# A change to a kernel

A Trainium2 kernel in raw Bass. Each change is traced through the code before it is run; then its result is given, and at the end why.

## The inputs

From the reference program:

~~~python
D_MODEL = 1024
BATCH = 1
SEQ = 256
DEPTH = 2
N_A = DEPTH // 2
N_B = DEPTH - N_A
N_META = 16
A_EXPAND = 128
A_HEADS = D_MODEL // A_EXPAND
A_DV = D_MODEL // A_HEADS
A_CHUNK = 64
B_HEADS = 16
B_HDIM = D_MODEL // B_HEADS
Q_BLOCK = 128
FG_BIAS_INIT = 2.0
D_FF = ((8 * D_MODEL // 3 + 63) // 64) * 64
CONV_W = 3
EPS = 1e-6
N_MIXERS = 2
N_GDN_LAYERS = (DEPTH + N_MIXERS - 1) // N_MIXERS
N_MLA_LAYERS = DEPTH // N_MIXERS
GDN_HEADS = 8
GDN_HEAD_DIM = 128
GDN_KEY_DIM = GDN_HEADS * GDN_HEAD_DIM
GDN_VALUE_DIM = GDN_HEADS * GDN_HEAD_DIM
GDN_CONV = 4
GDN_CHUNK = 64
GDN_IN = 2 * GDN_KEY_DIM + 2 * GDN_VALUE_DIM + 2 * GDN_HEADS
MLA_HEADS = 8
MLA_NOPE = 128
MLA_ROPE = 64
MLA_V = 128
MLA_Q_RANK = 384
MLA_KV_RANK = 256
MLA_IN = MLA_Q_RANK + MLA_KV_RANK + MLA_ROPE
ROPE_THETA = 10000.0
D_FF_2 = ((8 * D_MODEL + 3 * 256 - 1) // (3 * 256)) * 256
N_MOD = 6
_drawn_inputs = setup_inputs
def setup_inputs(seed=0):
    out = dict(first_inputs(seed))
    for name, value in second_inputs(seed + 1).items():
        if name != "x":
            out[name + "_2"] = value
    return out
def setup_inputs(seed=0):
    import zlib
    import numpy as np
    out = dict(_drawn_inputs(seed))
    spreads = {}
    factors = {'ada_b_2': 4.253,
     'norm_mix_g_2': 7.288,
     'norm_ffn_g_2': 5.751,
     'gdn_norm_g_2': 8.0,
     'mla_q_norm_g_2': 8.0,
     'mla_kv_norm_g_2': 8.0,
     'mla_w_uq_2': 2.704}
    for name, (base, spread) in spreads.items():
        noise = np.random.default_rng([zlib.crc32(name.encode()), seed]).standard_normal(out[name].shape)
        drawn = base * np.exp(spread * noise) if base else spread * noise
        out[name] = __import__('jax').numpy.asarray(drawn.astype(out[name].dtype))
    for name, factor in factors.items():
        out[name] = (out[name] * factor).astype(out[name].dtype)
    return out
~~~

## The kernel

This version passes the check below. Parts that the changes do not touch are left out, as marked.

~~~python
from contextlib import ExitStack
import concourse.bass as bass
from concourse import mybir
F32 = mybir.dt.float32
F32R = mybir.dt.float32r
ALU = mybir.AluOpType
ACT = mybir.ActivationFunctionType
AX = mybir.AxisListType
P = 128
D = 1024
KD = D // P
META = 16
SEQ = 256
T1 = META + SEQ
HEADS = 8
# ... lines 16 to 19 left out
EPS = 1e-6
NEG = -1e30
SLOTS = 4
LEAD = 3
# ... lines 24 to 43 stand in the diff
          + [(f"fox_{part}{g}", 1, 16) for g in range(4) for part in "kv"]
          + [("b_out", 4, 16), ("up1", 22, 16), ("down1", 16, 11)]
          + [("gdn_ab", 1, 8)] + [(f"gdn_{x}{g}", 1, 16) for x in "kqvg" for g in range(4)]
          + [("gdn_out", 4, 16), ("gu0", 22, 16), ("dn0", 16, 11)]
          + [("mla_in", 3, 16), ("uq", 3, 12), ("ukv", 4, 8), ("mla_out", 4, 16), ("gu1", 22, 16), ("dn1", 16, 11)])
SOURCE = {"fox_gate": ("fg", 0)}
for _g in range(4):
    SOURCE |= {f"a_{x}{_g}": ("a_in", 4 * i + _g) for i, x in enumerate("qfvg")}
    SOURCE |= {f"gdn_{x}{_g}": ("gdn_qkv", 4 * i + _g) for i, x in enumerate("qkv")} | {f"gdn_g{_g}": ("gdn_gate", _g)}
# ... lines 53 to 60 left out
class Signal:
    def __init__(self, ctx, nc, name):
        self.sem = ctx.enter_context(nc.semaphore(name))
        self.base = 0
    def at(self, n):
        return self.base + n
    def passed(self, n):
        self.base += n
def fused_model(nc, w, params_d, consts_d, hT_d, c_d, pos_d, out_d):
    with ExitStack() as ctx:
# ... lines 71 to 77 stand in the diff
        work = sbuf(ctx, "work", [P, KD, T1])
        mod = sbuf(ctx, "mod", [P, 2, 6, KD])
        modf = mod[:, :, :, :].rearrange("p l s k -> p (l s k)")
        mod_sum = sbuf(ctx, "mod_sum", [P, 2, 2])
        c_row = sbuf(ctx, "c_row", [P, D])
        raw = sbuf(ctx, "raw", [P, SLOTS, ITEM])
        w_hi = sbuf(ctx, "w_hi", [P, SLOTS, ITEM], F32R)
        w_lo = sbuf(ctx, "w_lo", [P, SLOTS, ITEM], F32R)
        bank = [ctx.enter_context(nc.psum_tensor(f"bank{i}", [P, 512], F32)) for i in range(8)]
        sigs = {}
        def sig(name):
            if name not in sigs:
                sigs[name] = Signal(ctx, nc, name)
            return sigs[name]
        def par(name, i=0, n=1, p0=0, p1=P):
            if isinstance(i, int):
                return params[p0:p1, PCOL[name] + i:PCOL[name] + i + n]
            return params[p0:p1, bass.ds(i + PCOL[name], n)]
        def con(name, c0=0, n=None, p0=0, p1=P):
            n = dict(CONSTS)[name] - c0 if n is None else n
            return consts[p0:p1, CCOL[name] + c0:CCOL[name] + c0 + n]
        ident, ones = con("ident"), con("ones")
        raw_loaded = [ctx.enter_context(nc.semaphore(f"raw_loaded{s}")) for s in range(SLOTS)]
# ... lines 101 to 104 left out
        starts, at = {}, 0
# ... lines 106 to 128 left out
        def load(sp, name, r, s):
            first, n, blocks = starts[name]
            if not isinstance(r, int) or r >= SLOTS:
                sp.wait_ge(lo_split.sem, r - (SLOTS - 1))
            source, at = SOURCE.get(name, (name, 0))
            sp.dma_start(raw[:, s, 0:blocks * P], w[source][r - first + at, :, :]).then_inc(raw_loaded[s], 16)
        mod_w = w["ada"]
        mod_loaded = [ctx.enter_context(nc.semaphore(f"mod_loaded{s}")) for s in range(2)]
        mod_used = sig("mod_used")
        mod_made = sig("mod_made")
        def mod_load(sp, room, a, s):
            sp.dma_start(room[:, s, :, :], mod_w[a, :, :].rearrange("p (t k) -> p t k", t=2)).then_inc(mod_loaded[s], 16)
# ... lines 141 to 171 left out
        class Product:
            def __init__(self, name, tiles, k_tiles, x_hi, x_lo, cols, act_out=None, dve_out=None, pool_out=None,
# ... lines 174 to 177 left out
                def where(r, s, t):
                    if halves:
                        return bank[4 * (first % 2) + ((s - first) % SLOTS) // 2]
                    return bank[4 * (s % 2) + t]
# ... lines 182 to 197 left out
                def sync(sp):
                    def step(r, s, turn):
# ... lines 200 to 204 left out
                        if hosts and local % every == 0:
                            a, slot, _ = mod_at(s, turn)
                            if not isinstance(a, int) or a + 2 < mod_first + hosts:
                                sp.wait_ge(mod_used.sem, a + 1)
                                mod_load(sp, room, a + 2, slot)
                    if hosts and room_free:
                        sp.wait_ge(item_done.sem, room_free)
                    if hosts and room_ready:
                        sp.wait_ge(room_ready[0].sem, room_ready[0].at(room_ready[1]))
# ... lines 214 to 479 left out
        class HeadNormEntry:
            def __init__(self, o, n, width, gain, gate, x_hi, x_lo, head_sq):
# ... lines 482 to 486 left out
                def act(act):
# ... lines 488 to 496 left out
                    for k in range(n):
                        act.wait_ge(logged.sem, logged.at(k + 1))
                        act.activation(head_sq[:, k, :], head_sq[:, k, :], ACT.Exp, scale=-0.5).then_inc(ready.sem, 1)
# ... lines 500 to 531 left out
        eps_col = sbuf(ctx, "eps_col", [P, 1])
        h_in, params_in, consts_in, c_in = sig("h_in"), sig("params_in"), sig("consts_in"), sig("c_in")
        c_ready = sig("c_ready")
        with nc.Block() as block:
            @block.sync
# ... lines 537 to 543 stand in the diff
                load(sp, A_ITEMS[LEAD], LEAD, LEAD)
            @block.vector
            def _(dve):
                dve.memset(eps_col[:, :], EPS)
# ... lines 548 to 551 left out
            def _(pe):
                pe.wait_ge(consts_in.sem, 16)
        def modulation_scales(layer, parts):
            with nc.Block() as block:
                @block.vector
                def _(dve):
                    for part, gains in parts:
                        dve.scalar_tensor_tensor(mod[:, layer, part, :], mod[:, layer, part, :], 1.0,
                                                 par(gains, layer * KD, KD), ALU.add, ALU.mult)
        gain1 = lambda layer, i: (lambda k: par("gains", (4 * layer + i) * KD + k))
        def up_product(layer, x_hi, x_lo, a_hi, a_lo, cols, up, conv, phase, entry):
# ... lines 563 to 566 left out
            value = sbuf(phase, f"value_{up}", [P, 2, width])
# ... lines 568 to 572 left out
            def act_out(act, j, s, where):
# ... lines 574 to 578 left out
                for t, dst in ((0, gate), (1, value)):
                    act.activation(dst[:, s % 2, :], where(t)[:, lead:width_in], ACT.Copy,
                                   scale=par("conv", j + ((layer * 3 + 2) * 2 + t) * FF_TILES)).then_inc(tapped.sem, 1)
            def dve_out(dve, j, s, where):
                if not conv:
                    return
                for tap in (1, 0):
                    back = 2 - tap
                    skip = max(0, back - lead)
                    for t, dst in ((0, gate), (1, value)):
# ... lines 589 to 593 left out
                        last = dve.scalar_tensor_tensor(
                            d, where(t)[:, lead + skip - back:width_in - back],
                            par("conv", j + ((layer * 3 + tap) * 2 + t) * FF_TILES), d, ALU.mult, ALU.add)
                        last.then_inc(conved.sem, 1)
            def act_late(act, j, s, where):
# ... lines 599 to 638 left out
        def down_product(down, a_hi, a_lo, out, sums, scope):
            def act_out(act, j, s, where):
                if s % 2 == 1:
# ... lines 642 to 644 left out
                    act.activation(d, where(0)[:, 0:out[1] - out[0]], ACT.Copy).then_inc(item_out.sem, 2)
            room = mod_room(scope, down)
            squares = sbuf(scope, f"branch_sq_{down}", [P, 4, T1]) if sums else None
            return Product(down, 1, HALF_FF, a_hi, a_lo, (0, out[1] - out[0]), act_out=None if sums else act_out,
                           halves=True, sums=sums and out, sqrt_next=True, squares=squares,
                           room=room, room_free=starts[down][0], x_ready=sig("a_split"))
        class Hgrn:
            def __init__(self, scope, x_hi, x_lo, q, f, v, g):
# ... lines 653 to 860 left out
                def scalar(act):
                    def head(i):
                        if i < HEADS:
# ... lines 864 to 869 left out
                            act.activation(e[:, y, :], b[:, y, :], ACT.Exp).then_inc(exped.sem, 1)
                            act.activation(k_in[:, y, :], b[:, y, :], ACT.Exp, scale=-1.0).then_inc(exped.sem, 1)
                        if 1 <= i <= HEADS:
                            act.wait_ge(diffed.sem, diffed.at(2 * i))
                            act.activation(f[:, i - 1, :], f[:, i - 1, :], ACT.Exp).then_inc(diff_exped.sem, 1)
# ... lines 875 to 892 left out
                    act.activation(lb[:, 1:3, :], lb[:, 1:3, :], ACT.Exp).then_inc(lb_exp.sem, 1)
# ... lines 894 to 958 left out
        class Fox:
            def __init__(self, scope, inner, heads):
# ... lines 961 to 1026 left out
                a_step, c_step, mask_made = sig("fg_act"), sig("fg_dve"), sig("fox_mask_made")
# ... lines 1028 to 1050 left out
                def tensor(pe):
# ... lines 1052 to 1074 left out
                    def head(i):
# ... lines 1076 to 1104 left out
                        if i >= 3:
# ... lines 1106 to 1113 left out
                            for y, (k0, kn) in enumerate(chunks):
                                turned = pt[:, j % 2, pt_off[y]:pt_off[y] + T1 - k0] if y else pt_meta[:, j % 2, :]
                                value = v_real[:, y - 1, f] if y else v_meta[:, f]
# ... lines 1117 to 1139 left out
                def vector(dve):
# ... lines 1141 to 1166 left out
                    for event in order:
# ... lines 1168 to 1191 left out
                        elif kind == "gates":
                            dve.memset(std[0:FOX_HEADS, :], 1.0).then_inc(ones_set.sem, 1)
                            dve.wait_ge(ones_set.sem, ones_set.at(1))
                            dve.wait_ge(a_step.sem, a_step.at(3))
# ... lines 1196 to 1212 left out
                def scalar(act):
# ... lines 1214 to 1239 left out
                    for event in order:
# ... lines 1241 to 1278 left out
                        elif kind == "gates":
                            tile_taken(act, tile("gate", 0))
                            act.activation(gates[:, 0, :], gates[:, 1, :], ACT.Abs).then_inc(a_step.sem, 1)
                            act.wait_ge(a_step.sem, a_step.at(1))
                            act.activation(gates[:, 0, :], gates[:, 0, :], ACT.Exp, scale=-1.0).then_inc(a_step.sem, 1)
                            act.wait_ge(a_step.sem, a_step.at(2))
                            act.activation(gates[:, 0, :], gates[:, 0, :], ACT.Ln, bias=1.0).then_inc(a_step.sem, 1)
# ... lines 1286 to 1290 left out
                def gpsimd(pool):
                    pool.memset(mask[:, 0:META + P], 0.0).then_inc(mask_made.sem, 1)
                    pool.tensor_copy(mask[:, META + P:T1], con("causal_qk")).then_inc(mask_made.sem, 1)
                    pool.tensor_scalar(c_rows[:, :], con("reset_hgrn"), 0.0, None, ALU.mult).then_inc(mask_made.sem, 1)
                    pool.tensor_tensor(pick[:, :], con("ident", 0, FOX_HEADS), con("ident", 32, FOX_HEADS),
                                       ALU.add).then_inc(mask_made.sem, 1)
                    pool.wait_ge(mask_made.sem, mask_made.at(4))
                    def stack(to, a, b, at):
                        for half in range(2):
                            for side, src in enumerate((a, b) if half == 0 else (b, a)):
# ... lines 1301 to 1326 left out
                def passed():
                    entry.passed()
                    for s_, n_ in ((half_done, len(halves)), (copied_out, len(copies)), (made_high, 2 * KD),
                                   (made_low, 2 * KD), (stacked, 12 * KD), (kv_made, KD), (x_read, KD - 1), (kv_high, KD),
                                   (kv_split, KD), (a_step, 3), (c_step, 4), (mask_made, 4), (ones_set, 1), (scored, n_heads),
# ... lines 1332 to 1338 left out
        class Gdn:
            def __init__(self, scope, qkvg, both, entry, x_hi, x_lo):
                H, C, groups, levels = HEADS, P, 4, 7
                q, k, v, g = (qkvg[:, i * H:(i + 1) * H, :] for i in range(4))
                LT, TT = both[:, 0, :, :], both[:, 1, :, :]
                decay = lambda h: v[:, h, :].rearrange("p (x c) -> p x c", x=2)
                T = g.rearrange("p h (x c) -> p (h x) c", x=2)
                room = lambda i, p0=0, p1=40: g[p0:p1, i, :]
                kbe, kdec = work[:, :, 0:P], work[:, :, P:2 * P]
                v1, S1 = kbe, kdec
# ... lines 1349 to 1355 stand in the diff
                late_q = sbuf(scope, "late_queries", [P, H, C])
                G, B, R, BR = 0, 32, 64, 96
                grown, beta, lean = (tok[:, :, i:i + H] for i in (G, B, R))
                half_done, tapped, conved, g_made = sig("gdn_half_done"), sig("tapped"), sig("conved"), sig("gates_made")
                silued, k_sq, ss_done = sig("silued"), sig("k_squared"), sig("k_sq_summed")
                a_step, d_step, p_step = sig("gdn_act"), sig("gdn_dve"), sig("gdn_pool")
                rows_turned, tok_made = sig("rows_turned"), sig("tok_made")
# ... lines 1363 to 1379 left out
                tiles = [("ab", 0)] + [(x, m) for x in "kqvg" for m in range(H)]
                turn = {t: i for i, t in enumerate(tiles)}
# ... lines 1382 to 1384 left out
                conv_at = {t: i for i, t in enumerate(t for t in tiles if t[0] in "kqv")}
                silu_order = [("k", m) for m in range(H)] + [("q", m) for m in range(H)] + [("v", m) for m in range(H)]
                silu_at = {t: i for i, t in enumerate(silu_order)}
                plan = []
                def at(pos, kind, *args):
                    plan.append((round(pos, 3), len(plan), kind, args))
# ... lines 1391 to 1401 left out
                for m in range(H):
# ... lines 1403 to 1423 left out
                for u in range(groups):
# ... lines 1425 to 1433 left out
                    for n, kind in enumerate(("r1", "r2", "r3", "o", "sum", "norm", "split")):
# ... lines 1435 to 1439 left out
                t_nth = {args: i for i, args in enumerate(a for kd, a in events if kd == "update" and a[1] < levels - 1)}
                slot_before = {}
                for u in range(groups):
                    mine = [a for kd, a in events if kd == "a" and a[0] // 2 == u // 2]
                    slot_before |= {a: mine[i - 1] if i else None for i, a in enumerate(mine)}
# ... lines 1445 to 1449 left out
                def tile_taken(eng, x, m):
                    if x == "ab":
                        eng.wait_ge(d_step.sem, d_step.at(1))
# ... lines 1453 to 1462 left out
                def sync(sp):
                    for r in range(first, final + 1):
                        load(sp, item_of(r + LEAD + SLOTS)[0], r + LEAD + SLOTS, (r + LEAD) % SLOTS)
                def tensor(pe):
                    def product_half(x, m, half):
# ... lines 1468 to 1478 left out
                                pe.wait_ge(entry.split.sem, entry.split.at(k_ + 1))
                            pe.matmul(o, w_hi[:, s, w_], x_hi[:, k_, :], start=k_ == 0, stop=False)
                            pe.matmul(o, w_hi[:, s, w_], x_lo[:, k_, :], start=False, stop=False)
                            last = pe.matmul(o, w_lo[:, s, w_], x_hi[:, k_, :], start=False, stop=k_ == KD - 1)
# ... lines 1483 to 1490 stand in the diff
                        pe.wait_ge(d_step.sem, d_step.at(9))
                        for x in range(2):
                            last = pe.transpose(bank[2][:, x * P:(x + 1) * P], rows[:, x * C:(x + 1) * C], ident)
                        last.then_inc(rows_turned.sem, 1)
                    def spread_rows(h):
# ... lines 1496 to 1501 left out
                        pe.matmul(bank[3][:, 0:SEQ], con("ident", BR + h, 1).broadcast_to([P, P]), rows[:, :],
                                  start=True, stop=True)
                        pe.matmul(bank[3][:, SEQ:SEQ + C], con("ident", G + h, 1).broadcast_to([P, P]), rows[:, C:2 * C],
# ... lines 1505 to 1507 left out
                        pe.matmul(bank[2][:, 0:SEQ], con("ident", G + h, 1).broadcast_to([P, P]), rows[:, :], start=True,
                                  stop=False, skip_group_check=True)
                        for x in range(2):
                            last = pe.matmul(bank[2][:, x * C:(x + 1) * C], ident, con("causal_kq"), start=False, stop=True,
                                             skip_group_check=True)
                        last.then_inc(spread.sem, 1)
                    def pair(h):
# ... lines 1515 to 1517 left out
                        for x in range(2):
                            at_ = (h % 2) * SEQ + x * C
                            last = pe.matmul(bank[4 + h // 2][:, at_:at_ + C], k[:, h, x * C:(x + 1) * C],
                                             ring[h % 2][:, x * C:(x + 1) * C], start=True, stop=True)
# ... lines 1522 to 1533 left out
                            pe.wait_ge(tt_new.sem, tt_new.at(nth["update", (u, l - 1)] + 1))
# ... lines 1535 to 1550 left out
                    def turn_v(m):
                        pe.wait_ge(silued.sem, silued.at(silu_at["v", m] + 1))
                        if m == 0:
                            pe.wait_ge(kt_out.sem, kt_out.at(3 * H))
# ... lines 1555 to 1559 left out
                    def score(h):
                        pe.wait_ge(silued.sem, silued.at(silu_at["q", h] + 1))
                        if h == 0:
                            pe.wait_ge(kb_made.sem, kb_made.at(H))
                            pe.wait_ge(decayed.sem, decayed.at(2 * H))
# ... lines 1565 to 1571 left out
                        pe.wait_ge(tt_new.sem, tt_new.at(nth["update", (u, levels - 1)] + 1))
# ... lines 1573 to 1595 left out
                    def outputs(u):
                        pe.wait_ge(r3_out.sem, r3_out.at(u + 1))
                        if u == 0:
                            pe.wait_ge(attned.sem, attned.at(H))
                            pe.wait_ge(q_dec.sem, q_dec.at(H))
# ... lines 1601 to 1609 left out
                    def sum_o(u):
                        pe.wait_ge(o_out.sem, o_out.at(2 * u + 2))
                        pe.wait_ge(q_sq.sem, q_sq.at(u + 1))
                        if u == 0:
                            pe.wait_ge(vt_out.sem, vt_out.at(2 * H))
# ... lines 1615 to 1624 left out
                            steps_[kind](*args)
                def flat(t, u):
                    return t[:, 4 * u:4 * u + 4, :].rearrange("p n c -> p (n c)")
                def vector(dve):
# ... lines 1629 to 1635 stand in the diff
                            d, o = {"k": k, "q": q, "v": v}[x][:, m, :], bank[turn[x, m] % 2]
                            column = ("qkv".index(x) * H + m) * 4
                            for tap in (2, 1, 0):
                                back = 3 - tap
                                if tap == 2:
                                    dve.wait_ge(tapped.sem, tapped.at(n + 1))
                                else:
                                    dve.wait_ge(conved.sem, conved.at(3 * n + 2 - tap))
                                dve.scalar_tensor_tensor(d[:, back:SEQ], o[:, 0:SEQ - back], par("gdn_conv", column + tap),
                                                         d[:, back:SEQ], ALU.mult, ALU.add).then_inc(conved.sem, 1)
# ... lines 1646 to 1657 stand in the diff
                        for x in range(2):
                            c = slice(x * C, (x + 1) * C)
                            dve.tensor_tensor_scan(rows[G:G + H, c], con("ones", p1=H), room(3, 0, H)[:, c], 0.0, ALU.mult,
                                                   ALU.add).then_inc(d_step.sem, 1)
                    def roots():
                        dve.wait_ge(a_step.sem, a_step.at(5))
                        dve.tensor_scalar(rows[R:R + H, :], room(4, B, B + H), -0.5, None, ALU.mult).then_inc(d_step.sem, 1)
                        dve.scalar_tensor_tensor(room(5, B, B + H), room(4, B, B + H), -0.5, room(3, B, B + H), ALU.mult,
                                                 ALU.add).then_inc(d_step.sem, 1)
                    def take_tok():
                        dve.wait_ge(rows_turned.sem, rows_turned.at(1))
# ... lines 1669 to 1671 left out
                        dve.tensor_tensor(lean[:, :, :], tok[:, :, R:R + H], tok[:, :, G:G + H],
                                          ALU.subtract).then_inc(tok_made.sem, 1)
                        dve.wait_ge(a_step.sem, a_step.at(8))
                        dve.tensor_tensor(grown[:, :, :], grown[:, :, :], tok[:, :, BR:BR + H],
                                          ALU.mult).then_inc(tok_made.sem, 1)
                    def spread_rows(h):
# ... lines 1678 to 1680 left out
                        else:
                            dve.wait_ge(ss_done.sem, ss_done.at(H))
                        dve.tensor_tensor(ring[h % 2], k[:, h, :], bank[3][:, 0:SEQ], ALU.mult).then_inc(kb_made.sem, 1)
# ... lines 1684 to 1710 left out
                    def norm(u):
# ... lines 1712 to 1714 left out
                        dve.scalar_tensor_tensor(y, y, par("gdn_norm"), flat(TT, u).rearrange("p (a t) -> p a t", a=2),
# ... lines 1716 to 1739 left out
                def scalar(act):
                    def read(x, m):
# ... lines 1742 to 1748 left out
                            return
                        if x == "v":
                            act.wait_ge(attned.sem, attned.at(m + 1))
                        column = ("qkv".index(x) * H + m) * 4 + 3
# ... lines 1753 to 1759 stand in the diff
                        act.activation(room(1), room(1), ACT.Exp, scale=-1.0).then_inc(a_step.sem, 1)
                        act.wait_ge(a_step.sem, a_step.at(3))
                        act.activation(room(1), room(1), ACT.Ln, bias=1.0).then_inc(a_step.sem, 1)
                    def silu(x, m):
# ... lines 1764 to 1766 left out
                    def roots():
                        act.wait_ge(ss_done.sem, ss_done.at(H))
                        act.wait_ge(d_step.sem, d_step.at(7))
                        act.activation(room(4, B, B + H), bank[3][B:B + H, 0:SEQ], ACT.Ln,
                                       bias=eps_col[B:B + H, 0:1]).then_inc(a_step.sem, 1)
                        act.wait_ge(d_step.sem, d_step.at(9))
                        act.activation(rows[BR:BR + H, :], room(5, B, B + H), ACT.Exp).then_inc(a_step.sem, 1)
                    def take_tok():
                        act.wait_ge(tok_made.sem, tok_made.at(1))
                        act.activation(beta[:, :, :], tok[:, :, B:B + H], ACT.Exp).then_inc(a_step.sem, 1)
                        act.wait_ge(tok_made.sem, tok_made.at(2))
                        act.activation(grown[:, :, :], tok[:, :, G:G + H], ACT.Exp).then_inc(a_step.sem, 1)
                    def spread_rows(h):
# ... lines 1780 to 1782 left out
                        for x in range(2):
                            act.activation(v[:, h, x * C:(x + 1) * C], bank[2][:, x * C:(x + 1) * C], ACT.Exp,
# ... lines 1785 to 1787 left out
                        act.activation(late_q[:, h, :], bank[3][:, SEQ:SEQ + C], ACT.Exp).then_inc(kt_out.sem, 1)
# ... lines 1789 to 1823 left out
                    def norm(u):
# ... lines 1825 to 1828 left out
                        act.activation(flat(TT, u), flat(TT, u), ACT.Exp, scale=-0.5).then_inc(ready.sem, 1)
# ... lines 1830 to 1844 left out
                    act.wait_ge(g_made.sem, g_made.at(H))
                    act.sem_inc(item_out.sem, len(names))
                def gpsimd(pool):
                    def square(m):
                        pool.wait_ge(silued.sem, silued.at(silu_at["k", m] + 1))
                        if m >= 2:
                            pool.wait_ge(ss_done.sem, ss_done.at(m - 1))
                        pool.tensor_tensor(ring[m % 2], k[:, m, :], k[:, m, :], ALU.mult).then_inc(k_sq.sem, 1)
                    def first_level(u):
                        n = slice(4 * u, 4 * u + 4)
                        pool.wait_ge(lt_made.sem, lt_made.at(2 * u + 2))
                        pool.tensor_tensor(TT[:, n, :], LT[:, n, :], con("levels", 0, P).unsqueeze(1).broadcast_to([P, 4, P]),
                                           ALU.mult).then_inc(tt_first.sem, 1)
                        pool.wait_ge(tt_first.sem, tt_first.at(2 * u + 1))
                        pool.tensor_tensor(TT[:, n, :], ident.unsqueeze(1).broadcast_to([P, 4, P]), TT[:, n, :],
                                           ALU.subtract).then_inc(tt_first.sem, 1)
                    def mask(u, l):
                        if slot_before[u, l]:
                            wait_a(pool, *slot_before[u, l])
                        pool.tensor_tensor(Lo[:, u // 2, :, :], LT[:, 4 * u:4 * u + 4, :],
                                           con("levels", l * P, P).unsqueeze(1).broadcast_to([P, 4, P]),
                                           ALU.mult).then_inc(lo_made.sem, 1)
                    def norm(u):
                        pool.wait_ge(o_out.sem, o_out.at(2 * u + 2))
# ... lines 1869 to 1875 stand in the diff
                            steps_[kind](*args)
                def passed():
# ... lines 1878 to 1884 stand in the diff
                                   (t_new, n_b - groups), (tt_new, n_b), (v_turned, H), (vt_out, 2 * H), (aq_done, H),
                                   (attned, H), (q_dec, H), (r1, groups), (r1_out, 2 * groups), (r2, groups),
                                   (r2_out, groups), (r3, groups), (r3_out, groups), (o_done, groups), (o_out, 2 * groups),
                                   (q_sq, groups), (o_summed, groups), (logged, groups), (ready, groups), (gated, groups),
                                   (normed, groups), (high, groups), (o_split, H), (lo_half, len(names))):
# ... lines 1890 to 1894 left out
        with ExitStack() as outer:
# ... lines 1896 to 1898 left out
            with ExitStack() as inner:
                room = mod_room(inner, "b_out")
                squares = sbuf(inner, "branch_sq_b_out", [P, 4, T1])
                b_out = Product("b_out", 2, KD, heads[:, :, 0, :], heads[:, :, 1, :], late, sums=late, sqrt_next=True,
                                room=room, room_free=starts["b_out"][0], squares=squares, x_ready=fox.split, x_step=2)
# ... lines 1904 to 1907 left out
        with ExitStack() as outer:
            qkvg = sbuf(outer, "qkvg", [P, 4 * HEADS, SEQ])
            pair_room = sbuf(outer, "coupling_inverse", [P, 4 * D])
            both = pair_room[:, :].rearrange("p (a n c) -> p a n c", a=2, c=P)
            room = pair_room[:, :].rearrange("p (s t d) -> p s t d", s=2, t=2)
# ... lines 1913 to 1916 left out
            run(gdn, Product("gdn_out", 2, KD, x_hi, x_lo, (0, SEQ),
                             act_out=copy_out("gdn_out", 2, work[:, :, META:T1], 0, SEQ), sqrt_next=True, room=room,
                             room_free=starts["gdn_out"][0], room_ready=(gdn.split, HEADS), x_ready=gdn.split))
        ffn_layer(0, real, modcol(0, 4), "gu0", "dn0", (modcol(0, 2), False), 0, shift=modcol(0, 3))
        modulation_scales(1, [(1, "norm_mix")])
        with ExitStack() as outer:
            k_nope = sbuf(outer, "k_nope", [P, 2 * HEADS, SEQ])
            q_mla = sbuf(outer, "q_mla", [P, HEADS + HEADS // 2, SEQ])
            latent = sbuf(outer, "latent", [P, 6, SEQ])
            sin_cos = sbuf(outer, "sin_cos", [P, 2, SEQ])
            rope_angles(nc, sbuf, sig, sin_cos, pos_d, con)
            with ExitStack() as phase:
# ... lines 1929 to 1934 left out
                entry = NormEntry(lambda k: latent[:, k, :], 3, whole, lambda k: par("q_norm", k), x_hi, x_lo, count=3 * P)
                product("uq", 4, 3, x_hi, x_lo, whole, act_out=copy_out("uq", 4, q_mla, 0, SEQ,
                                                                        scale=float(192 ** -0.5)), entry=entry)
                entry = NormEntry(lambda k: latent[:, 3 + k, :], 2, whole, lambda k: par("kv_norm2", k), x_hi, x_lo,
# ... lines 1939 to 1964 left out
        with nc.Block() as block:
# ... lines 1966 to 1975 left out
            def _(sp):
                for k in range(KD):
                    sp.wait_ge(entry.made.sem, entry.made.at(k + 1))
                    sp.dma_start(out_d[:, k, :], work[:, k, META:T1]).then_inc(stored.sem, 16)
                sp.wait_ge(stored.sem, KD * 16)
# ... lines 1981 to 2005 left out
def attention(nc, sbuf, sig, bank, name, n_heads, dv, chunks, logits, v_tok, out, con, ident, row_add=None):
# ... lines 2007 to 2012 left out
    pt_off, at = {}, 0
# ... lines 2014 to 2128 left out
def rope_angles(nc, sbuf, sig, sin_cos, pos_d, con):
# ... lines 2130 to 2135 left out
    with ExitStack() as scope:
        pos = sbuf(scope, "positions", [P, SEQ], mybir.dt.int32)
        a = sbuf(scope, "angles", [P, 4, SEQ])
        with nc.Block() as block:
            @block.sync
            def _(sp):
                sp.dma_start(pos[:, :], pos_d).then_inc(pos_in.sem, 16)
# ... lines 2143 to 2152 left out
                then(dve.tensor_scalar(ang, ang, con("inv_freq"), None, ALU.mult))
# ... lines 2154 to 2169 left out
def rotate(nc, sbuf, sig, bank, parts, sin_cos, con):
    rotated, sined, cosined, summed = sig("rotated"), sig("sined"), sig("cosined"), sig("rope_summed")
    tiles = [(part, t) for part, n in parts for t in range(n)]
    with ExitStack() as scope:
        other = sbuf(scope, "rope_other", [P, len(tiles), SEQ])
        with nc.Block() as block:
            @block.tensor
            def _(pe):
                for i, (x, t) in enumerate(tiles):
                    pe.matmul(bank[i][:, 0:SEQ], con("rotate"), x[:, t, :], start=True, stop=True).then_inc(rotated.sem, 1)
# ... lines 2180 to 2205 left out
def _pairs(a, b):
# ... lines 2207 to 2210 left out
    both = np.stack([fa.reshape(D, FF_TILES, P), fb.reshape(D, FF_TILES, P)], axis=2)
    return _blocks(both.reshape(D, 2 * n), KD, 2)
def _cols(v):
    return v.reshape(-1, P).T
def _layout(x):
    import numpy as np
    d_ff = x["ffn_w_down"].shape[1]
    w = {}
    ada = np.concatenate([x["ada_w_2"][0], x["ada_w_2"][1]], axis=1)
    w["ada"] = np.ascontiguousarray(ada.T.reshape(MOD_ITEMS, 2, P, D).transpose(0, 2, 1, 3)).reshape(MOD_ITEMS, P, 2 * D)
# ... lines 2221 to 2234 left out
    ab = np.zeros((D, P), np.float32)
    ab[:, 0:HEADS], ab[:, 32:32 + HEADS] = gw[:, 4 * D:4 * D + HEADS], gw[:, 4 * D + HEADS:]
# ... lines 2237 to 2239 left out
    w["mla_in"] = _blocks(np.concatenate([mi, mi[:, 640:704]], axis=1), KD, 2)
    uq = x["mla_w_uq_2"][0].reshape(384, HEADS, 192)
    w["uq"] = _blocks(np.concatenate([uq[:, :, :128].reshape(384, -1), uq[:, :, 128:].reshape(384, -1)], axis=1), 3, 4)
    ukv = x["mla_w_ukv_2"][0].reshape(256, HEADS, 256)
    w["ukv"] = _blocks(np.concatenate([ukv[:, :, :128].reshape(256, -1), ukv[:, :, 128:].reshape(256, -1)], axis=1), 2, 4)
    w["mla_out"] = _blocks(x["mla_w_out_2"][0], KD, 2)
    params = np.zeros((P, NPARAM), np.float32)
    def put(name, v, at=0):
        params[:v.shape[0], PCOL[name] + at:PCOL[name] + at + v.shape[1]] = v
    for l in range(2):
        for i in range(4):
            put("gains", _cols(x["norm_gains"][l, i]), (4 * l + i) * KD)
        for t in range(3):
            for half in range(2):
                v = np.zeros(FF_TILES * P, np.float32)
                v[:d_ff] = x["ffn_conv"][l, t, half * d_ff:(half + 1) * d_ff]
                put("conv", _cols(v), ((l * 3 + t) * 2 + half) * FF_TILES)
        put("norm_mix", _cols(x["norm_mix_g_2"][l]), l * KD)
        put("norm_ffn", _cols(x["norm_ffn_g_2"][l]), l * KD)
        put("ada_b", _cols(x["ada_b_2"][l]), l * 6 * KD)
        put("lb", _cols(x["a_lb_logits"][l]), l * KD)
    put("kv_norm", _cols(x["kv_norm"]))
    put("head_norm", _cols(x["a_head_norm"][0]))
    put("fg_b", x["fg_b"].reshape(-1, 1))
    put("final", _cols(x["final_norm_g_2"]))
    put("gdn_conv", x["gdn_conv_w_2"][0].reshape(3 * HEADS, P, 4).transpose(1, 0, 2).reshape(P, -1))
# ... lines 2266 to 2272 stand in the diff
    hT = np.ascontiguousarray(tokens.T.reshape(KD, P, T1).transpose(1, 0, 2))
    pos = np.ascontiguousarray(np.broadcast_to(x["positions_2"].astype(np.int32), (P, SEQ)))
    c = np.ascontiguousarray(np.broadcast_to(x["c_2"], (P, D)))
    return w, params, hT, c, pos
def _constants():
    import numpy as np
    c = np.zeros((P, NCONST), np.float32)
    def put(name, v):
        c[:, CCOL[name]:CCOL[name] + dict(CONSTS)[name]] = v
    row, col = np.arange(P)[:, None], np.arange(P)[None, :]
    put("ident", np.eye(P))
    put("ones", 1.0)
    put("causal_qk", np.where(col <= row, 0.0, NEG))
    put("causal_kq", np.where(row <= col, 0.0, NEG))
    put("chunk_kq", (row <= col) & (row // 64 == col // 64))
    levels = [(row // (2 * s) == col // (2 * s)) & (row % (2 * s) < s) & (col % (2 * s) >= s)
              for s in (1, 2, 4, 8, 16, 32, 64)]
    put("levels", np.concatenate(levels, axis=1))
# ... lines 2291 to 2297 stand in the diff
def kernel(**inputs):
    import numpy as _np
    import concourse.bacc as _bacc
    from concourse.bass_utils import run_bass_kernel_spmd as _run
# ... lines 2302 to 2304 left out
    arrays |= {"params": params, "consts": _constants(), "hT": hT, "c": c, "pos": pos}
# ... lines 2306 to 2308 left out
    fused_model(nc, {name: aps[f"w_{name}"] for name in w}, aps["params"], aps["consts"], aps["hT"], aps["c"], aps["pos"], out)
    r = _run(nc, [arrays], core_ids=[0])
    got = r.results[0]["out"]
    return _np.ascontiguousarray(got.transpose(2, 1, 0).reshape(1, SEQ, D))
~~~

## The check

Each version is built for the chip and then run in the instruction-level simulator with its race detector on. The run must end, and the outputs must be finite and agree with the reference within bounds. A version can fail by a data race, a semaphore race, a deadlock, NaN or inf, wrong values, a read of memory that it has not written, or a refusal by the build. The simulator fills memory that was never written with NaN and refuses most reads of bytes that still belong to an earlier tile. The race detector takes semaphore waits and drains, with what follows from them, as order. Queue order serves between TensorE's matmuls and transposes, except in the row-tile case below; on another engine it does not order a compute instruction's write after an earlier compute instruction's read, whatever the distance. It also counts as data races, when nothing orders them, two engines on one PSUM bank and 32-partition quadrant, reads included; two matmuls from different row tiles of one tiling mode into one bank and quadrant; and two Pool instructions in which different Q7 cores both read or both write the same 16 partitions, the cores being counted from each operand's start partition. A wait on an engine's compute instruction covers its earlier compute instructions. Most reads of SBUF or PSUM bytes last written under another tensor's name are refused, padding included.

## Change 1, to the kernel above

~~~diff
--- before.py
+++ after.py
@@ -24,20 +24,20 @@
 ITEM = 16 * P
 PARAMS = [("gains", 8 * KD), ("kv_norm", KD), ("head_norm", KD), ("lb", 2 * KD), ("conv", 2 * 3 * 2 * FF_TILES),
           ("fg_b", 1), ("norm_mix", 2 * KD), ("norm_ffn", 2 * KD), ("final", KD), ("ada_b", 2 * 6 * KD),
-          ("gdn_conv", 4 * 3 * HEADS), ("gdn_norm", 1), ("q_norm", 3), ("kv_norm2", 2), ("a_log", 1), ("dt_bias", 1),
-          ("gate_sign", 1)]
+          ("gdn_conv", 4 * 3 * HEADS), ("gdn_norm", 1), ("q_norm", 3), ("kv_norm2", 2), ("a_log", 1), ("dt_bias", 1)]
 PCOL, _at = {}, 0
 for _name, _n in PARAMS:
     PCOL[_name] = _at
     _at += _n
 NPARAM = _at
 CONSTS = [("ident", P), ("ones", P), ("causal_qk", P), ("causal_kq", P), ("chunk_kq", P), ("levels", 7 * P),
-          ("rotate", P), ("reset_hgrn", T1), ("one_col", 47), ("inv_freq", 1)]
+          ("rotate", P), ("reset_hgrn", T1), ("inv_freq", 1), ("reset_gdn", SEQ), ("ones_row", T1)]
 CCOL, _at = {}, 0
 for _name, _n in CONSTS:
     CCOL[_name] = _at
     _at += _n
 NCONST = _at
+NHELD = CCOL["reset_gdn"]
 A_ITEMS = [f"a_f{g}" for g in range(4)] + [f"a_{x}{g}" for g in range(4) for x in "qv"] + [f"a_g{g}" for g in range(4)]
 STREAM = ([(name, 1, 16) for name in A_ITEMS] + [("a_out", 4, 16), ("up0", 22, 16), ("down0", 16, 11)]
           + [(f"fox_q{g}", 1, 16) for g in range(4)] + [("fox_gate", 1, 8)]
@@ -71,7 +71,7 @@
         def sbuf(c, name, shape, dt=F32):
             return c.enter_context(nc.sbuf_tensor(name, shape, dt))
         params = sbuf(ctx, "feature_params", [P, NPARAM])
-        consts = sbuf(ctx, "constants", [P, NCONST])
+        consts = sbuf(ctx, "constants", [P, NHELD])
         h = sbuf(ctx, "h", [P, KD, T1])
         rstd = sbuf(ctx, "rstd", [P, T1])
         std = sbuf(ctx, "std", [P, T1])
@@ -537,7 +537,7 @@
             def _(sp):
                 sp.dma_start(h[:, :, :], hT_d).then_inc(h_in.sem, 16)
                 sp.dma_start(params[:, :], params_d).then_inc(params_in.sem, 16)
-                sp.dma_start(consts[:, :], consts_d).then_inc(consts_in.sem, 16)
+                sp.dma_start(consts[:, :], consts_d[:, 0:NHELD]).then_inc(consts_in.sem, 16)
                 for r in range(LEAD):
                     load(sp, A_ITEMS[r], r, r % SLOTS)
                 sp.dma_start(c_row[:, :], c_d).then_inc(c_in.sem, 16)
@@ -1349,7 +1349,8 @@
                 ring = [std[:, 0:SEQ], rstd[:, 0:SEQ]]
                 rows = sbuf(scope, "gate_rows", [P, SEQ])
                 tok = sbuf(scope, "gate_tok", [P, 2, P])
-                coef = sbuf(scope, "gate_coef", [P, 1])
+                coef = sbuf(scope, "gate_coef", [P, 2])
+                one_col = sbuf(scope, "one_column", [P, 47])
                 norm_eps = sbuf(scope, "head_norm_eps", [P, 1])
                 Lo = sbuf(scope, "coupling_level", [P, 2, 4, C])
                 LoT = sbuf(scope, "lo_t", [P, 2, 4, C])
@@ -1483,8 +1484,10 @@
                         if half:
                             last.then_inc((item_done if closes(x, m) else half_done).sem, 1)
                     def sum_k(m):
+                        if m == 0:
+                            pe.wait_ge(p_step.sem, p_step.at(5))
                         pe.wait_ge(k_sq.sem, k_sq.at(m + 1))
-                        pe.matmul(bank[3][0:40, 0:SEQ], con("one_col", 7 - m, 40), ring[m % 2], start=m == 0,
+                        pe.matmul(bank[3][0:40, 0:SEQ], one_col[:, 7 - m:47 - m], ring[m % 2], start=m == 0,
                                   stop=m == H - 1).then_inc(ss_done.sem, 1)
                     def turn_rows():
                         pe.wait_ge(a_step.sem, a_step.at(6))
@@ -1629,7 +1632,8 @@
                     def read(x, m):
                         if x == "ab":
                             tile_ready(dve, x, m)
-                            dve.tensor_scalar(room(0), bank[0][0:40, 0:SEQ], par("gate_sign", p1=40), par("dt_bias", p1=40),
+                            dve.wait_ge(p_step.sem, p_step.at(5))
+                            dve.tensor_scalar(room(0), bank[0][0:40, 0:SEQ], coef[0:40, 1:2], par("dt_bias", p1=40),
                                               ALU.mult, ALU.add).then_inc(d_step.sem, 1)
                         if x in "kqv":
                             n = conv_at[x, m]
@@ -1646,12 +1650,12 @@
                     def gates():
                         dve.wait_ge(d_step.sem, d_step.at(1))
                         dve.wait_ge(a_step.sem, a_step.at(1))
-                        dve.tensor_scalar(coef[0:40, :], coef[0:40, :], -1.0, None, ALU.mult).then_inc(d_step.sem, 1)
+                        dve.tensor_scalar(coef[0:40, 0:1], coef[0:40, 0:1], -1.0, None, ALU.mult).then_inc(d_step.sem, 1)
                         dve.wait_ge(a_step.sem, a_step.at(4))
                         dve.scalar_tensor_tensor(room(2), room(0), 0.0, room(1), ALU.max, ALU.add).then_inc(d_step.sem, 1)
                         dve.wait_ge(d_step.sem, d_step.at(3))
                         dve.tensor_scalar(room(3), room(2), coef[0:40, 0:1], None, ALU.mult).then_inc(d_step.sem, 1)
-                        dve.wait_ge(p_step.sem, p_step.at(1))
+                        dve.wait_ge(p_step.sem, p_step.at(5))
                         dve.tensor_scalar(rows[B:B + H, :], room(2, B, B + H), coef[B:B + H, 0:1], None,
                                           ALU.mult).then_inc(d_step.sem, 1)
                         dve.wait_ge(d_step.sem, d_step.at(4))
@@ -1753,7 +1757,7 @@
                         act.activation({"k": k, "q": q, "v": v}[x][:, m, :], o, ACT.Copy,
                                        scale=par("gdn_conv", column)).then_inc(tapped.sem, 1)
                     def gates():
-                        act.activation(coef[0:40, :], par("a_log", p1=40), ACT.Exp).then_inc(a_step.sem, 1)
+                        act.activation(coef[0:40, 0:1], par("a_log", p1=40), ACT.Exp).then_inc(a_step.sem, 1)
                         act.wait_ge(d_step.sem, d_step.at(1))
                         act.activation(room(1), room(0), ACT.Abs).then_inc(a_step.sem, 1)
                         act.wait_ge(a_step.sem, a_step.at(2))
@@ -1869,7 +1873,10 @@
                         pool.wait_ge(g_made.sem, g_made.at(2 * u + 2))
                         n = slice(2 * u, 2 * u + 2)
                         pool.tensor_tensor(k[:, n, :], k[:, n, :], g[:, n, :], ALU.mult).then_inc(gated.sem, 1)
-                    pool.memset(rows[:, :], 0.0).then_inc(p_step.sem, 1)
+                    for n, (d, value) in enumerate(((rows[:, :], 0.0), (coef[:, 1:2], 1.0), (one_col[:, :], 0.0),
+                                                    (one_col[:, 39:40], 1.0), (coef[32:64, 1:2], -1.0))):
+                        pool.memset(d, value).then_inc(p_step.sem, 1)
+                        pool.wait_ge(p_step.sem, p_step.at(n + 1))
                     steps_ = {"square": square, "first": first_level, "mask": mask, "norm": norm}
                     for kind, args in events:
                         if kind in steps_:
@@ -1878,7 +1885,7 @@
                     entry.passed()
                     n_b = groups * (levels - 1)
                     for s_, n_ in ((half_done, 2 * H), (tapped, 3 * H), (conved, 9 * H), (g_made, H), (silued, 3 * H),
-                                   (k_sq, H), (ss_done, H), (a_step, 8), (d_step, 9), (p_step, 1), (rows_turned, 1),
+                                   (k_sq, H), (ss_done, H), (a_step, 8), (d_step, 9), (p_step, 5), (rows_turned, 1),
                                    (tok_made, 3), (spread, H), (br_spread, H), (kb_made, H), (decayed, 2 * H),
                                    (kt_out, 3 * H), (paired, H), (lt_made, H), (tt_first, 2 * groups), (t_turned, groups),
                                    (t_first, groups), (lo_made, n_b), (a_done, n_b), (lot_out, n_b), (b_done, n_b),
@@ -2266,7 +2273,6 @@
     put("gdn_norm", _cols(x["gdn_norm_g_2"][0]))
     put("q_norm", _cols(x["mla_q_norm_g_2"][0]))
     put("kv_norm2", _cols(x["mla_kv_norm_g_2"][0]))
-    put("gate_sign", np.where(np.arange(40) < 32, 1.0, -1.0).reshape(-1, 1))
     put("a_log", x["gdn_a_log_2"][0].reshape(-1, 1))
     put("dt_bias", x["gdn_dt_bias_2"][0].reshape(-1, 1))
     tokens = np.concatenate([x["meta_tokens"], x["x"][0]], axis=0)
@@ -2291,7 +2297,9 @@
     put("rotate", np.where((col % 64 < 32) & (row == col + 32), -1.0, np.where((col % 64 >= 32) & (row == col - 32), 1.0, 0.0)))
     t = np.arange(T1)
     put("reset_hgrn", np.broadcast_to((t != 0) & ((t < META) | ((t - META) % 64 != 0)), (P, T1)))
-    put("one_col", np.broadcast_to(np.arange(47) == 39, (P, 47)))
+    t = np.arange(SEQ)
+    put("reset_gdn", np.broadcast_to(t % P != 0, (P, SEQ)))
+    put("ones_row", 1.0)
     exponent = (np.arange(P) % 32 * 2).astype(np.float64) / 64
     put("inv_freq", (10000.0 ** -exponent)[:, None])
     return c
~~~

### Trace

1. Hunks in order.
   - PARAMS loses its last entry `gate_sign`. CONSTS loses `one_col` and gains `reset_gdn` and `ones_row` at the tail, with `NHELD = CCOL["reset_gdn"]`.
   - The SBUF tensor `constants` narrows to `[P, NHELD]`.
   - The constants DMA reads `consts_d[:, 0:NHELD]`.
   - `coef` becomes `[P, 2]`, and `one_col` `[P, 47]` is a new SBUF tensor in the Gdn scope.
   - `sum_k` waits on `p_step.at(5)` at m == 0 and takes its stationary operand from `one_col`; it writes bank 3.
   - `read("ab")` on Vector waits on `p_step.at(5)` and uses `coef[0:40, 1:2]`; it reads bank 0.
   - `gates` on Vector slices column 0 of `coef` and waits at 5 instead of 1.
   - `gates` on Scalar writes column 0 only.
   - Pool issues five memsets, each followed by a wait.
   - `passed` counts 5 for `p_step`.
   - The host drops `put("gate_sign")` and `put("one_col")` and fills the two new tables.

2. Column tables. `gate_sign` was last in PARAMS, so no other PCOL entry moves.
   - In CONSTS, ident, ones, causal_qk, causal_kq and chunk_kq take 5·128 = 640, levels 896, rotate 128, and reset_hgrn 272, giving 1936. `inv_freq` now sits at 1936 and `reset_gdn` at 1937.
   - NHELD = 1937, and NCONST = 1937 + 256 + 272 = 2465.
   - Does a retained device read fall at or beyond 1937? The printed reads name ident, ones, causal_qk, causal_kq, levels, rotate, reset_hgrn and inv_freq, all below it. No printed read takes `reset_gdn` or `ones_row`.
   - `con` takes widths from CONSTS and positions from CCOL, so `inv_freq` is column 1936 on both host and device.

3. Constants DMA. The destination is `[128, 1937]` and the source slice `[128, 1937]` out of rows of 2465. Shapes agree, the last dim is contiguous, and one increment of 16 still meets `wait_ge(consts_in.sem, 16)`. Host fills: `np.broadcast_to(t % P != 0, (P, SEQ))` is 256 wide, matching its entry; `put("ones_row", 1.0)` broadcasts over 272. `t` is rebound after `reset_hgrn` is written, and `exponent` does not use it.

4. Space. `constants` shrinks from 1984 to 1937 columns, 188 bytes, and params by 4. The Gdn scope adds 188 for `one_col` and 4 for `coef`. The balance is zero apart from rounding of allocations, so no growth of note arises.

5. The Pool sequence, by hand. The pairs are n=0 `rows` 0.0, n=1 `coef[:, 1:2]` 1.0, n=2 `one_col` 0.0, n=3 `one_col[:, 39:40]` 1.0, n=4 `coef[32:64, 1:2]` −1.0. Each increments `p_step` and then Pool waits at base+1 through base+5.
   - Overwrites: n=3 rewrites bytes of n=2 after the wait at 3. n=4 rewrites part of n=1 after the wait at 4, which also covers n=1.
   - Core sharing: n=4 starts at partition 32, so counted from the operand start its core 0 writes partitions 32..47, which core 2 wrote in n=1. The Trainium skill's page on the GPSIMD engine says consecutive Pool instructions are not a barrier between the cores and that a wait on the producer's semaphore is needed. `pool.wait_ge(p_step.sem, p_step.at(n + 1))` stands between every pair, and the one after n=4 stands before `square` and the rest. All five operands are SBUF, so no PSUM access arises on Pool.

6. Final values. `coef` column 1 holds 1.0 on partitions 0..31, −1.0 on 32..63, and 1.0 above. Its reader takes 0:40, giving 32 ones and 8 minus ones, equal to the removed `np.where(np.arange(40) < 32, 1.0, -1.0)`. `one_col` holds 1 in column 39 alone, as `np.arange(47) == 39` did.

7. `sum_k` trips. m=0 takes columns 7:47, with the one at local 32; m=3 takes 4:44, local 35; m=7 takes 0:40, local 39. Widths are 40, so output rows 32..39 get the sums as before. Is `one_col` written before the first read? The m == 0 wait at 5 covers n=2 and n=3, and later trips follow on the same TensorE stream. `start=m == 0` is untouched. The operand is fp32, as the removed one was.

8. `read("ab")` on Vector. Operands are bank 0 rows 0:40, two fp32 `[40, 1]` scalars starting at partition 0, and output `room(0)` on rows from 0. The skill's Vector page asks two pointer scalars of one instruction to share a dtype; both are fp32. There is only one tensor input. The wait at 5 puts n=1 and n=4 before the read. The `d_step` increment stays single.

9. Column 0 of `coef`. Scalar writes `coef[0:40, 0:1]` with no wait on Pool. Does that meet Pool's memsets of the same tensor? In each partition Scalar holds bytes 0..3, while Pool holds bytes 4..7. The slices are disjoint, so no common byte needs an order. Vector then scales column 0 in place after `a_step.at(1)`, and both later scalar reads use 0:1. Those reads keep their waits at `d_step` 3 and, for `rows[B:B + H, :]`, the ordering already passed on Vector, since the multiply by −1 is instruction 2 on `d_step`. Column 0 on 0:40 is fully written before any read.

10. Users of `rows`. The gate write into `rows[B:B + H, :]` and the scan into `rows[G:G + H, c]` come after the Vector wait at 5, which covers the rows memset at 1. Scalar writes `rows[BR:BR + H, :]` after `d_step.at(9)`, hence also after it.

11. Could the new waits close a cycle? Pool's five memsets are printed ahead of the event loop and wait only on their own increments, so `p_step` reaches 5 without help from TensorE or Vector. Counting: five increments, `passed` adds 5, all from one engine in a forced order, so each wait value has one meaning. Missing `.passed` counts do not arise.

12. Names. In `gpsimd` the loop variables `n`, `d` and `value` are local; the helpers `first_level` and `norm` set their own `n`, and `square` uses `m`. `one_col` is a local of `__init__`, closed over by `sum_k`. Host `params` no longer indexes a missing PCOL key. Other lines using `con("one_col")` are not shown.

13. Weighing. The riskiest new access is the −1.0 memset on partitions 32..63, where another core rewrites bytes of the earlier 1.0 memset; the wait after each memset orders it, and the wait at 5 on Vector orders its reader. No step left a fault standing. The forecast is that the version runs to the end with the same values.

Verdict before the run: it passes the check (chance of passing: 95 in 100).

### Result

The version passed the check. It also gave the right result on a Trainium2 chip.

## Why change 1 passed

A near version failed with a data race:

~~~text
RaceCondition: Serialization hazard (Pool instruction with Q7 core 2 writing SBUF partitions 32-47 then Pool instruction with Q7 core 0 writing SBUF partitions 32-47): the earlier instruction is Pool instruction #222 and engine Pool is only synchronized with Pool instructions through #221 when the current instruction issues; two Q7 cores both reading, or both writing, the same 16 SBUF partitions at the same time can corrupt data and hang the Pool engine (seen on trn2 hardware). Make the Pool engine wait for the earlier instruction's completion before it issues the current one.
Earlier instruction:
[cut]
~~~

From that version to this one:

~~~diff
--- before.py
+++ after.py
@@ -1874,10 +1874,8 @@
                         n = slice(2 * u, 2 * u + 2)
                         pool.tensor_tensor(k[:, n, :], k[:, n, :], g[:, n, :], ALU.mult).then_inc(gated.sem, 1)
-                    pool.memset(rows[:, :], 0.0).then_inc(p_step.sem, 1)
-                    pool.memset(coef[0:32, 1:2], 1.0).then_inc(p_step.sem, 1)
-                    pool.memset(coef[32:64, 1:2], -1.0).then_inc(p_step.sem, 1)
-                    pool.memset(one_col[:, :], 0.0).then_inc(p_step.sem, 1)
-                    pool.wait_ge(p_step.sem, p_step.at(4))
-                    pool.memset(one_col[:, 39:40], 1.0).then_inc(p_step.sem, 1)
+                    for n, (d, value) in enumerate(((rows[:, :], 0.0), (coef[:, 1:2], 1.0), (one_col[:, :], 0.0),
+                                                    (one_col[:, 39:40], 1.0), (coef[32:64, 1:2], -1.0))):
+                        pool.memset(d, value).then_inc(p_step.sem, 1)
+                        pool.wait_ge(p_step.sem, p_step.at(n + 1))
                     steps_ = {"square": square, "first": first_level, "mask": mask, "norm": norm}
                     for kind, args in events:
~~~

The easiest place to break is the last of Pool's five memsets, `(coef[32:64, 1:2], -1.0)`. By the settled rule that a Pool instruction's Q7 cores are counted from its operand's start partition, its core 0 writes partitions 32 to 47. In the full-height memsets of `rows`, `coef[:, 1:2]` and `one_col`, starting at partition 0, those partitions belong to core 2. The GPSIMD page says consecutive Pool instructions are no barrier between cores and asks for a wait on the producer's semaphore. Here `pool.wait_ge(p_step.sem, p_step.at(n + 1))` follows every memset, the last included.

The near version had one wait, `p_step.at(4)`, behind four memsets. The message puts core 2 first and core 0 second on partitions 32-47, with Pool synchronized only through #221. The likely pair is the memset of `rows[:, :]` (#222) and that of `coef[32:64, 1:2]`, since `coef[0:32, 1:2]` reaches only cores 0 and 1 and `one_col` comes after. The bytes differ; the shared 16 partitions suffice.

Readers are held too: `sum_k` and Vector's `read` wait at 5, and Scalar writes only `coef[0:40, 0:1]`, not the column Pool fills.

The trace in hindsight. Step 5 decided it: it counted cores from the operand's start and found the wait between every pair of memsets. It named only the earlier `coef` memset as the core 2 partner; `rows` and `one_col` are partners as well, and the same waits cover them. The pass settles that the five ordered memsets and the waits at 5 satisfy the race detector, and the chip run gave the right result. Step 12 left open whether an unseen line still takes `con("one_col")`; the completed build shows none that is reached.

To carry over. When Pool instructions are added whose operands start at different partitions, count the Q7 cores from each start and look for a Pool wait or an explicit drain between any two in which different cores both read or both write the same 16 partitions, even when they touch different tensors.
